# A change to a kernel

A Trainium2 kernel in Tile. Each change is traced through the code before it is run; then its result is given, and at the end why.

## The inputs

From the reference program:

~~~python
D_MODEL = 1024
BATCH = 1
SEQ = 256
DEPTH = 2
DEC_BATCH = 1
DEC_SEQ = 1024
PAST_LEN = 512
GRID_W = 64
N_MIXERS = 2
N_HY_LAYERS = (DEPTH + 1) // 2
N_S5_LAYERS = DEPTH // 2
D_FF = -(-8 * D_MODEL // (3 * 256)) * 256
EPS = 1e-6
POS_BASE = 10000.0
HY_ORDER = 2
HY_EMB = 33
HY_BANDS = (HY_EMB - 1) // 2
HY_FO = 64
HY_SHORT = 3
HY_TARGET = 1e-2
HY_FAST = 0.3
HY_SLOW = 1.5
S5_GROUP = 16
S5_G = D_MODEL // S5_GROUP
S5_P = 64
kernel_name = 'hyena_s5_prefix_diffusion_step'
_first_inputs = setup_inputs
_narrow_inputs = setup_inputs
~~~

The reference program's inputs, by name, type and shape:

~~~text
x_prompt: float32 [1, 256, 1024]
x_sample: float32 [1, 1024, 1024]
state_s5: float32 [1, 1, 2, 2, 64, 64]
c: float32 [1, 1024]
c_ctx: float32 [1024]
norm1_g: float32 [2, 1024]
norm2_g: float32 [2, 1024]
final_g: float32 [1024]
ada_w: float32 [2, 1024, 6144]
ada_b: float32 [2, 6144]
ffn_w13: float32 [2, 1024, 5632]
ffn_w2: float32 [2, 2816, 1024]
hy_in_w: float32 [1, 1024, 3072]
hy_in_b: float32 [1, 3072]
hy_conv_w: float32 [1, 3, 3072]
hy_conv_b: float32 [1, 3072]
hy_pe_w1: float32 [1, 33, 64]
hy_pe_b1: float32 [1, 64]
hy_pe_w2: float32 [1, 64, 64]
hy_pe_b2: float32 [1, 64]
hy_pe_w3: float32 [1, 64, 4096]
hy_freq: float32 [1, 64]
hy_fbias: float32 [1, 2, 1024]
hy_out_w: float32 [1, 1024, 1024]
hy_out_b: float32 [1, 1024]
s5_A_re: float32 [1, 2, 64, 64]
s5_A_im: float32 [1, 2, 64, 64]
s5_log_dt: float32 [1, 2, 64]
s5_B_re: float32 [1, 2, 64, 64, 16]
s5_B_im: float32 [1, 2, 64, 64, 16]
s5_C_re: float32 [1, 2, 64, 16, 64]
s5_C_im: float32 [1, 2, 64, 16, 64]
s5_D: float32 [1, 1024]
s5_glu_w: float32 [1, 1024, 2048]
s5_glu_b: float32 [1, 2048]
~~~

## The kernel

This version passes the check below. Parts that the changes do not touch are left out, as marked.

~~~python
from contextlib import ExitStack
import math
import numpy as np
import concourse.bass as bass
import concourse.tile as tile
from concourse import mybir
F32 = mybir.dt.float32
F32R = mybir.dt.float32r
I32 = mybir.dt.int32
AF = mybir.ActivationFunctionType
ALU = mybir.AluOpType
AX = mybir.AxisListType
PSUM = bass.MemoryType.PSUM
DRAM = bass.MemoryType.DRAM
D = 1024
KD = 8
FF = 2816
NF = FF // 128
TB = [512, 512, 256]
COND = [0, 0, 1]
EPS = 1e-6
class Ctx:
    pass
def split_weight(K, raw, hi, lo):
    K.nc.scalar.copy(hi, raw)
    K.nc.vector.tensor_tensor(out=lo, in0=raw, in1=hi.bitcast(F32), op=ALU.subtract)
def mm3(nc, ps, wh, wl, xh, xl, first, last):
# ... lines 28 to 38 stand in the diff
    nc.scalar.activation(out=sq, in_=x, func=AF.Square)
    nc.gpsimd.tensor_tensor(out=st, in0=st, in1=sq, op=ALU.add)
# ... lines 41 to 47 stand in the diff
def rms_factor(K, ps, tb, scratch):
    nc = K.nc
    r = K.st[tb]
    ms, t = scratch(TB[tb]), scratch(TB[tb])
    nc.scalar.activation(out=ms, in_=ps, func=AF.Identity, scale=1.0 / D, bias=K.eps)
    nc.scalar.activation(out=r, in_=ms, func=AF.Abs_reciprocal_sqrt)
    nc.vector.tensor_tensor(out=t, in0=r, in1=r, op=ALU.mult)
    nc.vector.scalar_tensor_tensor(out=t, in0=t, scalar=-0.5, in1=ms, op0=ALU.mult, op1=ALU.mult)
    nc.vector.scalar_tensor_tensor(out=r, in0=t, scalar=1.5, in1=r, op0=ALU.add, op1=ALU.mult)
def norm_split(w, K, tb, k, x, A, B, hi, lo):
    nc = K.nc
    ci = COND[tb]
    nc.vector.scalar_tensor_tensor(out=w, in0=x, scalar=A(k, ci), in1=K.st[tb], op0=ALU.mult, op1=ALU.mult)
    if tb == 0:
        nc.scalar.activation(out=hi, in_=w, func=AF.Identity, bias=B(k, ci))
        nc.vector.scalar_tensor_tensor(out=lo, in0=w, scalar=B(k, ci), in1=hi.bitcast(F32), op0=ALU.add, op1=ALU.subtract)
    else:
        nc.scalar.activation(out=w, in_=w, func=AF.Identity, bias=B(k, ci))
        nc.scalar.copy(hi, w)
        nc.gpsimd.tensor_tensor(out=lo, in0=w, in1=hi.bitcast(F32), op=ALU.subtract)
def gemm_pools(K, c):
    tc = K.tc
    hp = c.enter_context(tc.tile_pool(name="H", bufs=1, reuse_waits="tile"))
    K.H = [(hp.tile([128, KD, n], F32R, name=f"hh{i}"), hp.tile([128, KD, n], F32R, name=f"hl{i}")) for i, n in enumerate(TB)]
    K.rawp = c.enter_context(tc.tile_pool(name="raw", bufs=2, reuse_waits="tile"))
    K.wp = c.enter_context(tc.tile_pool(name="w", bufs=5, reuse_waits="tile"))
    K.np = c.enter_context(tc.tile_pool(name="nw", bufs=4, reuse_waits="tile"))
def load_w(K, src):
    raw = K.rawp.tile([128, KD, 128], F32, tag="raw", name="raw")
    K.nc.sync.dma_start(out=raw, in_=src)
    hi = K.wp.tile([128, KD, 128], F32R, tag="hi", name="hi")
    lo = K.wp.tile([128, KD, 128], F32R, tag="lo", name="lo")
    split_weight(K, raw, hi, lo)
    return hi, lo
def product(K, ws, tb):
    n = TB[tb]
    ps = [K.psum.tile([128, 512], F32, tag="ps", name="ps")[:, :n] for _ in ws]
    for k in range(KD):
        for p, w in zip(ps, ws):
            mm3(K.nc, p, w[0][:, k, :], w[1][:, k, :], K.H[tb][0][:, k, :], K.H[tb][1][:, k, :], k == 0, k == KD - 1)
    return ps
class Ffn:
    def __init__(self, K, mod, w13, w2):
        self.K, (self.A, self.B, self.G), self.w13, self.w2 = K, mod, w13, w2
        self.W, self.g = {}, {}
    def load(self, f):
        w2 = self.w2[f * 128:(f + 1) * 128, :].rearrange("p (k m) -> p k m", m=128)
        self.W[f] = [load_w(self.K, src) for src in (self.w13[f, :, 0], self.w13[f, :, 1], w2)]
    def prep(self, tb):
        K = self.K
        stat_r(K, tb, row(K.np))
        for k in range(KD):
            norm_split(row(K.np)(TB[tb]), K, tb, k, K.X[tb][:, k, :], self.A, self.B, K.H[tb][0][:, k, :], K.H[tb][1][:, k, :])
    def up(self, gp, f, tb):
        K, n = self.K, TB[tb]
        nc = K.nc
        ps = product(K, self.W[f][:2], tb)
        sa = row(K.np)(n)
        nc.scalar.activation(out=sa, in_=ps[0], func=AF.Silu)
        nc.vector.tensor_tensor(out=sa, in0=sa, in1=ps[1], op=ALU.mult)
        gh = gp.tile([128, 512], F32R, tag="gh", name="gh")[:, :n]
        gl = gp.tile([128, 512], F32R, tag="gl", name="gl")[:, :n]
# ... lines 110 to 126 stand in the diff
            steps = [(f, tb) for f in range(NF) for tb in range(3)]
            for i, (f, tb) in enumerate(steps):
# ... lines 129 to 139 stand in the diff
C1 = 6.28125
C2 = float(np.float32(TWO_PI - C1).view(np.uint32) & np.uint32(0xFFFFF000)) if False else 0.0019350051879882812
C3 = TWO_PI - C1 - C2
PI_S = 3.1415925
def reduce_2pi(K, eng, a, t):
    eng.tensor_scalar(out=t, in0=a, scalar1=1.0 / TWO_PI, scalar2=MAGIC, op0=ALU.mult, op1=ALU.add)
# ... lines 146 to 149 left out
def split(K, src, hi, lo):
    K.nc.scalar.copy(hi, src)
    K.nc.vector.tensor_tensor(out=lo, in0=src, in1=hi.bitcast(F32), op=ALU.subtract)
def ada_setup(K, io, p):
    nc = K.nc
    cs = p.tile([128, KD, 2], F32, name="cs")
    nc.sync.dma_start(out=cs, in_=io["condT"])
    K.cond = p.tile([128, KD, 32], F32, name="cond")
    nc.vector.memset(K.cond, 0.0)
    nc.scalar.activation(out=K.cond[:, :, 0:2], in_=cs, func=AF.Silu)
    K.sel = p.tile([128, 2], F32, name="sel")
    nc.sync.dma_start(out=K.sel, in_=io["sel"])
    K.adab = p.tile([128, 2, 48], F32, name="adab")
    nc.sync.dma_start(out=K.adab, in_=io["ada_bT"])
def ada_block(K, io, p, l, nb, bufs):
    nc = K.nc
    ps = K.psum.tile([128, 512], F32, tag="ps", name="ps")
    for half in range(2):
        w = p.tile([128, 4, 512], F32, tag="adaw", name="adaw", bufs=bufs)
        nc.sync.dma_start(out=w, in_=io["ada_w"][l, half * 512:half * 512 + 512, nb * 512:(nb + 1) * 512].rearrange("(k p) n -> p k n", p=128))
        for j in range(4):
            nc.tensor.matmul(ps[32 * j:32 * j + 32, :], K.cond[:, half * 4 + j, :], w[:, j, :], start=(half == 0), stop=(half == 1), tile_position=(0, 32 * j))
    ev = p.tile([128, 512], F32, tag="adae", name="adae", bufs=1)
    nc.scalar.copy(ev, ps)
    pm = K.psum.tile([128, 8], F32, tag="ps", name="pm")
# ... lines 175 to 177 left out
    nc.vector.tensor_tensor(out=m, in0=pm.rearrange("p (a b) -> p a b", b=2), in1=K.adab[:, l, nb * 4:nb * 4 + 4].unsqueeze(2).to_broadcast([128, 4, 2]), op=ALU.add)
    if nb in (3, 9):
        norm_scale(K, l, nb // 9)
def norm_scale(K, l, i):
    s = 1 + 3 * i
    K.nc.vector.scalar_tensor_tensor(
        out=K.An[l, i], in0=K.mod[l][:, s * 8:s * 8 + 8, :], scalar=1.0,
        in1=K.normg[:, l * 2 + i].unsqueeze(2).to_broadcast([128, 8, 2]), op0=ALU.add, op1=ALU.mult)
def ada_stream(K, io, p, cols):
    nc = K.nc
    left = {(l, i): 8 for l in range(2) for i in range(2)}
    W, EV = {}, {}
    def load(i):
        l, col = cols[i]
        W[i] = p.tile([128, KD, 128], F32, tag="adaw", name="adaw", bufs=2)
        nc.sync.dma_start(out=W[i], in_=io["ada_w"][l, :, col * 128:(col + 1) * 128].rearrange("(k p) n -> p k n", p=128))
    def first(i):
        w = W.pop(i)
        ps = K.psum.tile([128, 512], F32, tag="ps", name="ps")
        for k in range(KD):
            j = 32 * (k % 4)
            nc.tensor.matmul(ps[j:j + 32, :128], K.cond[:, k, :], w[:, k, :], start=(k < 4), stop=(k >= 4), tile_position=(0, j))
        EV[i] = p.tile([128, 128], F32, tag="adae", name="adae", bufs=2)
        nc.scalar.copy(EV[i], ps[:, :128])
    def second(i):
        l, col = cols[i]
        pm = K.psum.tile([128, 512], F32, tag="ps", name="pm")
        nc.tensor.matmul(pm[:, :2], EV.pop(i), K.sel, start=True, stop=True)
        nc.vector.tensor_tensor(out=K.mod[l][:, col, :], in0=pm[:, :2], in1=K.adab[:, l, col:col + 1].to_broadcast([128, 2]), op=ALU.add)
# ... lines 207 to 214 left out
    for i in range(n + 1):
        yield
        if i < n:
            first(i)
# ... lines 219 to 222 left out
def mod_cols(K, l, i):
    m = K.mod[l]
    A = lambda k, ci: K.An[l, i][:, k, ci:ci + 1]
    B = lambda k, ci: m[:, (3 * i) * 8 + k, ci:ci + 1]
    G = lambda k, ci: m[:, (3 * i + 2) * 8 + k, ci:ci + 1]
# ... lines 228 to 230 left out
CUT = 176
def load_f(K, io, c, side="left"):
    fp = c.enter_context(K.tc.tile_pool(name="F", bufs=1, side=side, reuse_waits="tile"))
    K.F = [fp.tile([128, LATW + CTXW], F32R, name=f"F{i}") for i in range(2)]
    for i in range(2):
        K.nc.gpsimd.dma_start(out=K.F[i], in_=io["F"][i])
# ... lines 237 to 240 left out
def filters(K, io):
    nc, tc = K.nc, K.tc
    V, P = nc.vector, nc.gpsimd
    ADD, SUB, MUL = ALU.add, ALU.subtract, ALU.mult
    with ExitStack() as c:
        wp = c.enter_context(tc.tile_pool(name="w3", bufs=1, reuse_waits="tile"))
        dp = c.enter_context(tc.tile_pool(name="dec", bufs=1, reuse_waits="tile"))
        hp = c.enter_context(tc.tile_pool(name="fhd", bufs=1, reuse_waits="tile"))
        cp = c.enter_context(tc.tile_pool(name="fc", bufs=1, reuse_waits="tile"))
        h2h = cp.tile([128, 1280], F32R, name="h2h")
        h2l = cp.tile([64, 1280], F32R, name="h2l")
        m3 = [cp.tile([128, M3W], F32R, name=f"m3{i}") for i in range(2)]
        W3, DEC, HD, ACC, SD, FB = {}, {}, {}, {}, {}, {}
        def load_db(db):
# ... lines 255 to 257 left out
            nc.scalar.copy(w, raw)
# ... lines 259 to 263 left out
        with ExitStack() as c2:
            p = c2.enter_context(tc.tile_pool(name="mlp", bufs=1, reuse_waits="tile"))
# ... lines 266 to 276 left out
            for lhs, rhs, M, dst, bc in ((w1, zT, 64, a1, 0), (w2, a1, 128, a2, 1)):
                o = 0
                for n in TB:
                    ps = K.psum.tile([128, 512], F32, tag="ps", name="ps")
                    nc.tensor.matmul(ps[:M, :n], lhs, rhs[:, o:o + n], start=True, stop=True)
                    V.tensor_scalar(out=dst[:, o:o + n], in0=ps[:M, :n], scalar1=bf[:M, bc:bc + 1], scalar2=bf[:M, 2:3], op0=ADD, op1=MUL)
# ... lines 283 to 286 left out
            nc.scalar.copy(h2h, a2)
# ... lines 288 to 290 left out
            x_stats(K, io, p, c2.enter_context(tc.tile_pool(name="xn", bufs=3, reuse_waits="tile")))
# ... lines 292 to 294 left out
        sp = c.enter_context(tc.tile_pool(name="fsd", bufs=6, reuse_waits="tile"))
        kp = c.enter_context(tc.tile_pool(name="fk", bufs=1, reuse_waits="tile"))
# ... lines 297 to 303 left out
        def gen(u, pr):
# ... lines 305 to 307 left out
            for i in range(2):
                tt = pr * 2 + i
                ps = K.psum.tile([128, 2, 256], F32, tag="ps", name="ps")
# ... lines 311 to 314 left out
                V.tensor_tensor(out=hd[:, i], in0=ps, in1=dec[:, tt:tt + 1, :].to_broadcast([128, 2, 256]), op=MUL)
# ... lines 316 to 320 left out
            else:
                ab = hp.tile([128, 2, 2, 256], F32, tag="ab", name="ab")
                nc.scalar.activation(out=ab, in_=hd, func=AF.Abs)
                P.tensor_tensor(out=ACC[u, L], in0=ACC[u, L], in1=ab, op=ADD)
        def fold(u, L):
            acc = ACC[u, L]
            P.tensor_tensor(out=acc[:, 0], in0=acc[:, 0], in1=acc[:, 1], op=ADD)
            P.tensor_tensor(out=acc[:, 0, 0], in0=acc[:, 0, 0], in1=acc[:, 0, 1], op=ADD)
        def norm(u, L):
# ... lines 330 to 332 left out
            ps = K.psum.tile([128, 512], F32, tag="ps", name="ps")
            nc.tensor.matmul(ps[0:1, 0:256], K.ones[:, 0:1], acc, start=True, stop=True)
            for ch in range(2):
                nc.tensor.matmul(ps[:, 256 + 2 * ch:258 + 2 * ch], acc[:, ch * 128:(ch + 1) * 128], K.ones[:, 0:2], start=True, stop=True)
            row = hp.tile([1, 256], F32, tag="row", name="row")
# ... lines 338 to 359 left out
        EV = {}
        def odd(u, kt, part):
            if part == 0:
                EV[u, kt, 1] = kp.tile([128, 2, 2, 256], F32, tag="Eo", name="Eo", bufs=2)
            ps = K.psum.tile([128, 2, 256], F32, tag="ps", name="ps")
            for h in range(2):
                if part == 0:
                    acc3(ps[:, h], [(lambda i, nt=nt, r=r: Fw(i, r, h, nt, kt), lambda i, nt=nt, r=r: S(u, i, h, r, nt)) for r in (1, 3) for nt in range(2)])
                else:
                    ri = 1 - h
# ... lines 370 to 376 left out
                ps = K.psum.tile([128, 2, 256], F32, tag="ps", name="ps")
# ... lines 378 to 398 left out
                ps = K.psum.tile([128, 2, 256], F32, tag="ps", name="ps")
# ... lines 400 to 452 left out
def x_stats(K, io, p, np_):
    nc = K.nc
    o = 0
    for tb, n in enumerate(TB):
        ps = K.psum.tile([128, 512], F32, tag="ps", name="ps")
        for k in range(KD):
# ... lines 459 to 470 left out
            sq = np_.tile([128, 512], F32, tag="nw", name="sq")
# ... lines 472 to 475 left out
def hyena_in(K, io):
    nc, tc = K.nc, K.tc
    A, B, _ = mod_cols(K, 0, 0)
    with ExitStack() as c:
        def operand(tb):
            p = c.enter_context(tc.tile_pool(name=f"hh{tb}", bufs=1, reuse_waits="tile"))
            return [p.tile([128, KD, TB[tb]], F32R, name=f"h{x}{tb}") for x in "hl"]
        H = [operand(0)]
        rp = c.enter_context(tc.tile_pool(name="hraw", bufs=2, reuse_waits="tile"))
        zp = c.enter_context(tc.tile_pool(name="hz", bufs=2, reuse_waits="tile"))
        hp = c.enter_context(tc.tile_pool(name="hc", bufs=1, reuse_waits="tile"))
        wp = c.enter_context(tc.tile_pool(name="hw", bufs=2, reuse_waits="tile"))
        H += [operand(1), operand(2)]
        sp = c.enter_context(tc.tile_pool(name="hs", bufs=1, reuse_waits="tile"))
# ... lines 490 to 497 left out
        for tb, n in enumerate(TB):
# ... lines 499 to 505 left out
            if tb == 0:
                W = load(0)
# ... lines 508 to 531 left out
            hl = [sp.tile([128, TT, 128], F32R if m < 8 else F32, tag=f"st{i}", name="st") for i in range(2 if m < 8 else 1)]
            for t0 in range(0, TT, 4):
                nt = min(4, TT - t0)
                ps = K.psum.tile([128, 4, 128], F32, tag="ps", name="ps")
# ... lines 536 to 545 left out
        for m in range(24):
# ... lines 547 to 549 left out
            for tb, n in enumerate(TB):
                ps = K.psum.tile([128, 512], F32, tag="ps", name="ps")
# ... lines 552 to 555 left out
                if tb == 0:
                    if m < 23:
                        W = load(m + 1)
# ... lines 559 to 563 left out
def hyena_core(K, io):
    nc, tc = K.nc, K.tc
    with ExitStack() as c:
        load_f(K, io, c, "right")
        vp = c.enter_context(tc.tile_pool(name="vr", bufs=1, side="right", reuse_waits="tile"))
        gp = c.enter_context(tc.tile_pool(name="G", bufs=1, reuse_waits="tile"))
        G = [gp.tile([128, LATW + CTXW], F32R, name=f"G{i}") for i in range(2)]
        pp = c.enter_context(tc.tile_pool(name="pl", bufs=4, reuse_waits="tile"))
        kp = c.enter_context(tc.tile_pool(name="kp", bufs=2, reuse_waits="tile"))
        zp = c.enter_context(tc.tile_pool(name="zp", bufs=1, reuse_waits="tile"))
        ADD, SUB, MUL = ALU.add, ALU.subtract, ALU.mult
        parts = [(nc.vector, slice(0, CUT)), (nc.gpsimd, slice(CUT, 256))]
        def pl(tag, n, bufs):
            return pp.tile([128, n // 256, 256], F32, tag=tag, name=tag, bufs=bufs)
        def fwd(vh, vl, ctx, kt):
            R = 2 if ctx else 4
# ... lines 580 to 584 left out
                    ps = K.psum.tile([128, 2, 256], F32, tag="ps", name="ps")
# ... lines 586 to 593 left out
        def point(E, Kt, ctx, between):
            R = 2 if ctx else 4
# ... lines 596 to 635 left out
        def split_hi(Z, ctx):
# ... lines 637 to 639 left out
            for eng, sl in parts:
                nc.scalar.copy(zh[:, :, sl], Z[:, :, sl])
            return zh, zl, Z
        def split_lo(eng, zh, zl, Z):
            sl = dict((e.engine, s) for e, s in parts)[eng.engine]
            eng.tensor_tensor(out=zl[:, :, sl], in0=Z[:, :, sl], in1=zh[:, :, sl].bitcast(F32), op=SUB)
        order = [(0, 0), (0, 1), (1, 0), (0, 2), (1, 1), (0, 3), (1, 2), (1, 3)]
        units = [(g, o, db, ctx, kt) for g, (o, db) in enumerate(order) for ctx, kt in ((False, 0), (False, 1), (True, 0))]
# ... lines 648 to 664 left out
        def load_k(u):
            g, o, db, ctx, kt = units[u]
            R = 2 if ctx else 4
            KT[u] = kp.tile([128, 2 * R, 256], F32, tag="K", name="K")
# ... lines 669 to 672 left out
        def inverse(u, zh, zl):
            g, o, db, ctx, kt = units[u]
            if ctx:
                ACC[g, 1] = [K.psum.tile([128, 2, 256], F32, tag="ps", name="ps")]
# ... lines 677 to 679 left out
            R, nts = (2, 1) if ctx else (4, 2)
            if o == 0:
                for r in range(R):
                    for nt in range(nts):
                        out = acc[0][:, r] if ctx else acc[r][:, nt]
                        for ri in range(2):
                            q = gcol(r, ri, kt, ctx) + nt * 128
                            first = ri == 0 and kt == 0 and nt == 0 and (r == 0 or not ctx)
                            last = ri == 1 and (r == 1 if ctx else kt == 1 and nt == 1)
                            mm3(nc, out, G[0][:, q:q + 128], G[1][:, q:q + 128], zh[:, 2 * r + ri], zl[:, 2 * r + ri], first, last)
                return
            w = 128 if ctx else 256
            for ch in range(2):
                zs = slice(ch * 128, ch * 128 + 128)
                for r in range(R):
                    out = acc[0][:, ch, r * 128:(r + 1) * 128] if ctx else acc[ch * 2 + r // 2][:, r % 2]
                    for ri in range(2):
                        q = gcol(r, ri, kt, ctx)
                        first = ri == 0 and kt == 0 and (r == ch == 0 if ctx else r % 2 == 0)
                        last = ri == 1 and (r == ch == 1 if ctx else kt == 1 and r % 2 == 1)
                        mm3(nc, out, zh[:, 2 * r + ri, zs], zl[:, 2 * r + ri, zs], G[0][:, q:q + w], G[1][:, q:q + w], first, last)
        def evac(u):
            g, o, db, ctx, kt = units[u]
            acc = ACC.pop((g, int(ctx)))
            if o == 0:
                for r, ps in enumerate(acc):
# ... lines 706 to 709 left out
            for ch in range(2):
                for i in range(1 if ctx else 2):
                    y = K.st[i if not ctx else ch]
                    nc.scalar.copy(y[:, :n], acc[0][:, ch] if ctx else acc[ch * 2 + i].rearrange("p a b -> p (a b)"))
# ... lines 714 to 747 left out
        for eng, _ in parts:
# ... lines 749 to 755 left out
def hyena_out(K, io, nxt):
    nc, tc = K.nc, K.tc
    _, _, g = mod_cols(K, 0, 0)
    with ExitStack() as c:
        sp = c.enter_context(tc.tile_pool(name="os", bufs=3, reuse_waits="tile"))
        W = {m: load_w(K, io["hy_outp"][m]) for m in range(3)}
        gb = sp.tile([128, KD, 2], F32, name="gb", bufs=1)
        nc.vector.tensor_tensor(out=gb, in0=K.mod[0][:, 16:24, :], in1=K.hyoutb.unsqueeze(2).to_broadcast([128, 8, 2]), op=ALU.mult)
        o = 0
        for tb, n in enumerate(TB):
            for k in range(KD):
# ... lines 767 to 774 left out
        for tb, n in enumerate(TB):
            nc.sync.dma_start(out=K.X[tb], in_=K.xp[:, :, o:o + n])
            o += n
            for k in range(KD):
                x = K.X[tb][:, k, :]
                nc.scalar.activation(out=x, in_=x, func=AF.Identity, bias=gb[:, k, COND[tb]:COND[tb] + 1])
        order = [(m, tb) for tb in range(3) for m in range(3)] + [(m, tb) for m in range(3, KD) for tb in range(3)]
        for m, tb in order:
            if tb == 0 and 0 < m < KD - 2:
                W[m + 2] = load_w(K, io["hy_outp"][m + 2])
            if (m, tb) == (KD - 1, 0):
                nxt.load(0)
            ps, = product(K, [W[m]], tb)
            x = K.X[tb][:, m, :]
            nc.vector.scalar_tensor_tensor(out=x, in0=ps, scalar=g(m, COND[tb]), in1=x, op0=ALU.mult, op1=ALU.add)
            stat_add(K, K.np, tb, x, m == 0)
            if m == KD - 1 and tb:
# ... lines 792 to 797 left out
    V = K.nc.vector
# ... lines 799 to 801 left out
    V.tensor_scalar(out=r, in0=x, scalar1=88.5, scalar2=-87.0, op0=ALU.min, op1=ALU.max)
    V.tensor_scalar(out=k, in0=r, scalar1=1.0 / LN2, scalar2=MAGIC, op0=ALU.mult, op1=ALU.add)
    V.tensor_scalar(out=k, in0=k, scalar1=MAGIC, scalar2=None, op0=ALU.subtract)
    for c in (LN2H, LN2L):
        V.scalar_tensor_tensor(out=r, in0=k, scalar=-c, in1=r, op0=ALU.mult, op1=ALU.add)
    V.tensor_scalar(out=p, in0=r, scalar1=1.0 / 40320, scalar2=None, op0=ALU.mult)
    for i in range(7, 1, -1):
        V.scalar_tensor_tensor(out=p, in0=p, scalar=1.0 / math.factorial(i), in1=r, op0=ALU.add, op1=ALU.mult)
    V.scalar_tensor_tensor(out=p, in0=p, scalar=1.0, in1=r, op0=ALU.add, op1=ALU.mult)
    V.tensor_scalar(out=k, in0=k, scalar1=8388608.0 + 127.0, scalar2=None, op0=ALU.add)
    V.tensor_scalar(out=k.bitcast(I32), in0=k.bitcast(I32), scalar1=23, scalar2=None, op0=ALU.logical_shift_left)
    V.scalar_tensor_tensor(out=out, in0=p, scalar=1.0, in1=k, op0=ALU.add, op1=ALU.mult)
# ... lines 814 to 822 left out
def s5_tables(K, io):
    nc, tc = K.nc, K.tc
    V, P = nc.vector, nc.gpsimd
    ADD, SUB, MUL = ALU.add, ALU.subtract, ALU.mult
    def TT_(eng, out, a, b, op):
        eng.tensor_tensor(out=out, in0=a, in1=b, op=op)
    pair = lambda x: (x[:, 0], x[:, 1])
    with ExitStack() as c:
        cp = c.enter_context(tc.tile_pool(name="s5c", bufs=1, side="right", reuse_waits="tile"))
        co = cp.tile([128, 2, 64], F32, name="co")
        pin = cp.tile([128, 2, 64, 8], F32, name="pin")
# ... lines 834 to 840 stand in the diff
            nc.sync.dma_start(out=a, in_=io["s5a"])
            ar, ai = a[:, 0], a[:, 1]
            t = lambda nm: p.tile([128, 64], F32, name=nm, tag=nm)
            dt, mag, ph, cs, sn, s1 = (t(x) for x in ("dt", "mag", "ph", "cs", "sn", "s1"))
            q = (t("q0"), t("q1"))
            exp_to(K, p, dt, a[:, 2], 64)
# ... lines 847 to 850 left out
            V.tensor_scalar(out=cs, in0=ph, scalar1=math.pi / 2, scalar2=None, op0=ADD)
# ... lines 852 to 854 left out
            TT_(V, K.rho, mag, mag, MUL)
            TT_(V, K.rho, K.rho, K.rho, MUL)
            TT_(V, K.rho, K.rho, K.rho, MUL)
            qq = p.tile([128, 2, 64], F32, name="qq")
            def unit(x):
                TT_(V, qq, x, x, MUL)
                TT_(V, qq[:, 0], qq[:, 0], qq[:, 1], ADD)
                V.tensor_scalar(out=qq[:, 0], in0=qq[:, 0], scalar1=-0.5, scalar2=1.5, op0=MUL, op1=ADD)
                TT_(V, x, x, qq[:, 0:1].to_broadcast([128, 2, 64]), MUL)
            def square(out, x):
# ... lines 865 to 867 left out
                unit(out)
            g_ = p.tile([128, 2, 2, 64], F32, name="gu")
            V.tensor_copy(out=g_[:, 0, 0], in_=cs)
            V.tensor_copy(out=g_[:, 0, 1], in_=sn)
            unit(g_[:, 0])
            square(g_[:, 1], g_[:, 0])
            square(g_[:, 0], g_[:, 1])
            square(K.u8, g_[:, 0])
            V.tensor_copy(out=pu[:, 0], in_=K.u8)
            for i in range(6):
# ... lines 878 to 892 stand in the diff
            TT_(V, pw[:, 1, 0], mag, cs, MUL)
            TT_(V, pw[:, 1, 1], mag, sn, MUL)
            u = p.tile([128, 8, 64], F32, name="u")
            w = p.tile([128, 8, 64], F32, name="w")
            planes = lambda x: (x[:, :, 0], x[:, :, 1])
            for n in (1, 2, 4):
                cmul(V, planes(pw[:, n + 1:2 * n + 1]), planes(pw[:, 1:n + 1]), planes(pw[:, n:n + 1].to_broadcast([128, n, 2, 64])), (u[:, :n], w[:, :n]))
# ... lines 900 to 904 left out
            TT_(V, dt, dt, mag, ADD)
# ... lines 906 to 910 left out
            for ri in range(2):
                V.tensor_copy(out=pin[0:64, ri], in_=r(pw[0:64, 7::-1])[:, ri])
                V.tensor_copy(out=pin[64:128, ri], in_=r(pw[64:128, 0:8])[:, ri])
            for h, x in ((slice(0, 64), pw[0:64, 1:9]), (slice(64, 128), pw[64:128, 8:0:-1])):
                cmul(V, pair(pout[h]), pair(r(x)), pair(K.u8[h].unsqueeze(3).to_broadcast([64, 2, 64, 8])),
                     [z[h].rearrange("p e g -> p g e") for z in (u, w)], conj=True)
        bp = c.enter_context(tc.tile_pool(name="s5b", bufs=1, side="right", reuse_waits="tile"))
# ... lines 918 to 925 left out
        for k in range(8):
# ... lines 927 to 932 left out
            P.tensor_scalar(out=Cn, in0=C, scalar1=-1.0, scalar2=None, op0=MUL)
            T1 = bp.tile([128, 4, 8, 16], F32, tag="T1", name="T1")
            T2 = bp.tile([128, 4, 8, 16], F32, tag="T2", name="T2")
            g = slice(k * 8, k * 8 + 8)
            cr, ci = (co[:, i, g].unsqueeze(2).to_broadcast([128, 8, 16]) for i in range(2))
            q1, q2 = (x.rearrange("p a g h -> p (a g) h")[:, :8] for x in (T1, T2))
            TT_(V, q1, B[:, 0], cr, MUL)
            TT_(V, q2, B[:, 1], ci, MUL)
            TT_(V, Bb[:, 0], q1, q2, SUB)
            TT_(V, q1, B[:, 1], cr, MUL)
            TT_(V, q2, B[:, 0], ci, MUL)
            TT_(V, Bb[:, 1], q1, q2, ADD)
            def spread(out, pw, m, mn):
                for a in (0, 4):
                    gs = slice(k * 8 + a, k * 8 + a + 4)
                    bm = lambda x: x[:, a:a + 4].unsqueeze(2).to_broadcast([128, 4, 8, 16])
                    bp_ = lambda x: x[:, gs].unsqueeze(3).to_broadcast([128, 4, 8, 16])
                    TT_(P, T1, bp_(pw[:, 0]), bm(m[:, 0]), MUL)
                    TT_(P, T2, bp_(pw[:, 1]), bm(m[:, 1]), MUL)
                    TT_(P, out[:, 0, a:a + 4], T1, T2, SUB)
                    TT_(P, T1, bp_(pw[:, 0]), bm(mn[:, 1]), MUL)
                    TT_(P, T2, bp_(pw[:, 1]), bm(mn[:, 0]), MUL)
                    TT_(P, out[:, 1, a:a + 4], T1, T2, ADD)
# ... lines 956 to 962 left out
            fl = lambda x: x.rearrange("p j h -> p (j h)")
            for g2 in range(4):
                ps = K.psum.tile([128, 2, 2, 128], F32, tag="ps", name="ps")
                for i in range(2):
                    for ri in range(2):
                        nc.tensor.transpose(ps[:, i, ri], fl(Ti[:, ri, g2 * 2 + i]), K.ident)
                tst = bp.tile([128, 2, 2, 128], F32, tag="tst", name="tst", bufs=2)
                nc.scalar.copy(tst, ps)
                nc.sync.dma_start(out=K.tin[k][:, g2 * 2:g2 * 2 + 2], in_=tst)
            ps = K.psum.tile([128, 8, 32], F32, tag="ps", name="ps")
            for gl in range(8):
                for ri in range(2):
                    nc.tensor.matmul(ps[:, gl], fl(Ti[:, ri, gl]), cbd[:, ri, gl], start=(ri == 0), stop=(ri == 1))
            nc.scalar.copy(kd[:, g], ps)
            ps = K.psum.tile([128, 8, 16], F32, tag="ps", name="ps")
# ... lines 978 to 981 left out
            V.scalar_tensor_tensor(out=f2(l0), in0=K.ident, scalar=Dv[:, k:k + 1], in1=f2(ps), op0=MUL, op1=ADD)
            TT_(V, l0, l0, msk.unsqueeze(2).to_broadcast([128, 8, 16]), MUL)
            l1 = bp.tile([128, 16], F32, tag="l1", name="l1", bufs=2)
            V.tensor_reduce(out=l1, in_=l0.rearrange("p g h -> p h g"), axis=AX.X, op=ADD)
            nc.sync.dma_start(out=K.kd[g, :, 7, :].rearrange("g h x -> (g h) x"), in_=l1)
            To = bp.tile([128, 2, 8, 8, 16], F32, tag="To", name="To")
            spread(To, pout, C, Cn)
# ... lines 989 to 995 stand in the diff
                    e = min(n, 32)
                    cmul(V, pair(W[:, :, :, n + a:n + a + e]), pair(W[:, :, :, a:a + e]),
                         pair(pu[:, i, :, g].unsqueeze(3).to_broadcast([128, 2, 8, e])), [x[:, :, :e] for x in t])
            nc.sync.dma_start(out=K.rot[k], in_=W)
            yield
        for j in range(7):
# ... lines 1002 to 1005 left out
WG = 162
def s5_scan(K, io, outs):
    nc, tc = K.nc, K.tc
    V, P, S_ = nc.vector, nc.gpsimd, nc.scalar
    ADD, SUB, MUL = ALU.add, ALU.subtract, ALU.mult
    A, B, _ = mod_cols(K, 1, 0)
    seg = ((0, slice(1, 129)), (1, slice(130, 162)))
    fl = lambda x: x.rearrange("p g c -> p (g c)")
    with ExitStack() as c:
        zp = c.enter_context(tc.tile_pool(name="sz", bufs=1, reuse_waits="tile"))
# ... lines 1016 to 1028 stand in the diff
        nc.sync.dma_start(out=q[0], in_=io["state"])
        tiny = [zp.tile([128, 64], F32, name=f"tiny{i}") for i in range(2)]
        pair = lambda x: (x[:, 0], x[:, 1])
        cmul(V, pair(hin), pair(q[0]), pair(K.u8), tiny)
        U, R, Y = {}, {}, {}
        def tmp(name):
            return tp.tile([128, 8, WG], F32, tag="t", name=name)
        def norm(k):
            h = tmp("h")
            P.memset(h[:, :, 0:130:129], 0.0)
            for tb, n in enumerate(TB):
# ... lines 1040 to 1045 left out
                    v = lambda x: x.rearrange("p (q c jj) -> p q c jj", q=2, jj=4)
                for i in range(2):
                    V.scalar_tensor_tensor(out=ov[:, i], in0=v(xv)[:, i], scalar=A(k, COND[tb]), in1=v(K.st[tb])[:, i], op0=MUL, op1=MUL)
            for ci, s in seg:
                S_.activation(out=h[:, :, s], in_=h[:, :, s], func=AF.Identity, bias=B(k, ci))
            S_.dma_start(out=K.ug[k].rearrange("j q c -> q j c"), in_=h)
        def enter(k):
            u = U[k] = up.tile([128, 8, WG], F32, tag="u", name="u")
            nc.sync.dma_start(out=fl(u), in_=K.ug[k].rearrange("j (h g) c -> (j h) (g c)", g=8))
            ti = up.tile([128, 8, 2, 128], F32, tag="w", name="ti")
# ... lines 1056 to 1064 stand in the diff
                n = g1 - g0
                gs = slice(g0, g1)
# ... lines 1067 to 1073 stand in the diff
                V.tensor_tensor(out=a[:, gs], in0=ps[1], in1=t[:, 1, gs], op=MUL)
            P.tensor_tensor(out=r[:, 0], in0=r[:, 0], in1=a, op=ADD)
# ... lines 1076 to 1096 stand in the diff
            P.tensor_tensor(out=b, in0=zr, in1=ti, op=MUL)
            V.tensor_tensor(out=hr, in0=zr, in1=tr, op=MUL)
            V.tensor_tensor(out=hi, in0=zi, in1=tr, op=MUL)
            V.tensor_tensor(out=hr, in0=hr, in1=a, op=SUB)
            P.tensor_tensor(out=hi, in0=hi, in1=b, op=ADD)
        def leave(k):
            u, h = U.pop(k), R.pop(k)
            wo = up.tile([128, 2, 8, 128], F32, tag="w", name="wo")
            nc.sync.dma_start(out=wo, in_=K.wout[k])
            it = up.tile([128, 8, 128], F32, tag="it", name="it", bufs=1)
            for j in range(8):
                nc.sync.dma_start(out=it[j * 16:j * 16 + 16], in_=K.kd[k * 8:k * 8 + 8, :, 7 - j:15 - j, :].rearrange("g h s x -> h g (s x)"))
            y = tmp("y")
            for g0, g1 in ((0, 3), (3, 6), (6, 8)):
                n = g1 - g0
                ps = K.psum.tile([128, 3, WG], F32, tag="ps", name="ps")
# ... lines 1113 to 1120 stand in the diff
        norm(1)
        for k in range(KD + 2):
            if k + 2 < KD:
                norm(k + 2)
            if k < KD:
                enter(k)
            if 0 < k <= KD:
# ... lines 1128 to 1130 left out
        cmul(V, pair(q[1]), pair(fin), pair(K.w31), tiny)
        nc.sync.dma_start(out=outs["state"], in_=q[1])
def s5_glu(K, io, nxt):
    nc, tc = K.nc, K.tc
    V = nc.vector
    _, _, g1 = mod_cols(K, 1, 0)
    with ExitStack() as c:
        yp = c.enter_context(tc.tile_pool(name="gy", bufs=2, reuse_waits="tile"))
        W = [load_w(K, io["glup"][s * 8]) for s in range(2)]
        for k in range(KD):
            y = yp.tile([128, 8, WG], F32, tag="y", name="y")
# ... lines 1142 to 1153 left out
        for m in range(KD):
            if m:
                W = [load_w(K, io["glup"][s * 8 + m]) for s in range(2)]
            if m == KD - 1:
                nxt.load(0)
            for tb, n in enumerate(TB):
                ps = product(K, W, tb)
# ... lines 1161 to 1169 left out
                stat_add(K, K.np, tb, x, m == 0)
                if m == KD - 1 and tb:
                    nxt.prep(tb - 1)
        nxt.prep(2)
def final_norm(K, outs, tb):
    nc = K.nc
    o, n = sum(TB[:tb]), TB[tb]
    stat_r(K, tb, row(K.np))
    for k in range(KD):
        x = K.X[tb][:, k, :]
        nc.vector.scalar_tensor_tensor(out=x, in0=x, scalar=K.normg[:, 4, k:k + 1], in1=K.st[tb], op0=ALU.mult, op1=ALU.mult)
# ... lines 1181 to 1184 left out
        self.pool, self.both, self.n = pool, True, 0
    def tile(self, shape, dt, tag, name):
        if tag == "ps" and self.both:
            self.n += 1
            tag = ("ps", "acc")[self.n % 2]
        return self.pool.tile(shape, dt, tag=tag, name=name)
def body(tc, io, outs, stop=None):
    nc = tc.nc
    K = Ctx()
    K.nc, K.tc = nc, tc
    with ExitStack() as c:
        K.psum = PsumPool(c.enter_context(tc.tile_pool(name="psum", bufs=4, space=PSUM)))
        cp = c.enter_context(tc.tile_pool(name="const", bufs=1, reuse_waits="tile"))
        dr = c.enter_context(tc.tile_pool(name="scratch", bufs=1, space=DRAM))
        def const(name, shape, dt=F32):
            t = cp.tile(shape, dt, name=name)
            nc.sync.dma_start(out=t, in_=io[name])
            return t
        K.ones = cp.tile([128, 128], F32, name="ones")
        nc.vector.memset(K.ones, 1.0)
        K.eps = cp.tile([128, 1], F32, name="eps")
        nc.vector.memset(K.eps, EPS)
        K.ident = const("ident", [128, 128])
        K.normg = const("normg", [128, 5, 8])
        K.pe1 = const("pe1", [128, 4, 16])
        K.pe2 = const("pe2", [128, 4, 4, 16])
        K.convw = const("convw", [128, 24, 4])
        K.hyinb = const("hyinb", [128, 24])
        K.hyoutb = const("hyoutb", [128, 8])
        K.mod = [cp.tile([128, 48, 2], F32, name=f"mod{l}") for l in range(2)]
        K.An = {(l, i): cp.tile([128, 8, 2], F32, name=f"an{l}{i}") for l in range(2) for i in range(2)}
        K.nrm = cp.tile([128, 2, 8, 2], F32, name="nrm")
        K.kspec = dr.tile([2, 4, 2, 128, 8, 256], F32, name="kspec")
        K.kspecx = dr.tile([2, 4, 128, 4, 256], F32, name="kspecx")
        K.vTh = dr.tile([4, 128, TT, 256], F32, name="vTh")
        K.vTl = dr.tile([4, 128, TT, 256], F32, name="vTl")
        K.x1T = dr.tile([4, 128, TT, 256], F32, name="x1T")
        K.x2 = dr.tile([8, 128, 1280], F32, name="x2")
        K.tin = dr.tile([8, 128, 8, 2, 128], F32, name="tin")
        K.wout = dr.tile([8, 128, 2, 8, 128], F32, name="wout")
        K.kd = dr.tile([64, 16, 15, 16], F32, name="kd")
        K.ug = dr.tile([8, 8, 128, WG], F32, name="ug")
# ... lines 1227 to 1232 stand in the diff
        K.st = [cp.tile([128, n], F32, name=f"st{i}") for i, n in enumerate(TB)]
        K.glub = const("glub", [128, 16])
        K.yv = dr.tile([128, 8, 1280], F32, name="yv")
        ada_setup(K, io, cp)
        filters(K, io)
        if stop == "fil":
            return
        hyena_in(K, io)
        K.psum.both = False
        hyena_core(K, io)
        K.psum.both = True
        xp = c.enter_context(tc.tile_pool(name="X", bufs=1, reuse_waits="tile"))
        K.X = [xp.tile([128, KD, n], F32, name=f"x{i}") for i, n in enumerate(TB)]
        def dump():
            o = 0
            for tb, n in enumerate(TB):
# ... lines 1249 to 1269 left out
def trig(L, R):
    n = L // R
    th = np.pi * (2 * np.arange(n) + 1) / (2 * L)
    t = R * np.arange(n)[None, :, None] + np.arange(R)[:, None, None]
# ... lines 1274 to 1280 left out
def class_order():
    lat = np.arange(1024).reshape(256, 4).T.reshape(-1)
    ctx = np.arange(256).reshape(128, 2).T.reshape(-1)
    return lat, ctx
def constants(pc):
# ... lines 1286 to 1296 left out
    for L, perm in ((1024, lat), (256, ctx)):
# ... lines 1298 to 1302 left out
        zs.append(z[perm])
        ds.append(np.exp(-t * deltas[None]).astype(f)[perm])
# ... lines 1305 to 1310 left out
    pe1 = emb(16).T[pc[:512]].reshape(4, 128, 16).transpose(1, 0, 2)
    pe2 = emb(64).T[pc[:512]].reshape(4, 128, 16, 4).transpose(1, 0, 3, 2)
# ... lines 1313 to 1316 left out
    r = dict(gmask=gmask, F=F, Fm3=Fm3, G=G, zT=z.T, decay=decay, pe1=pe1, pe2=pe2, sel=sel, ident=np.eye(128, dtype=f))
# ... lines 1318 to 1321 left out
def layout(i):
# ... lines 1323 to 1326 left out
    a["xT"] = x.T.reshape(8, 128, 1280).transpose(1, 0, 2)
# ... lines 1328 to 1356 left out
def restore(yT, state):
    lat, ctx = class_order()
    pc = np.arange(1024).reshape(8, 8, 16).transpose(0, 2, 1).reshape(-1)
    y = yT.transpose(1, 0, 2).reshape(1024, 1280).T
# ... lines 1361 to 1363 left out
    st = state.reshape(2, 64, 2, 64).transpose(0, 2, 3, 1)
    return yx[None], yl[None], np.ascontiguousarray(st)[None, None]
def kernel(**inputs):
# ... lines 1367 to 1370 left out
    io = {k[3:]: nc.dram_tensor(k, v.shape, mybir.dt.from_np(v.dtype), kind="ExternalInput").ap() for k, v in arrays.items()}
    outs = {
        "yT": nc.dram_tensor("out_yT", (128, 8, 1280), F32, kind="ExternalOutput").ap(),
        "state": nc.dram_tensor("out_state", (128, 2, 64), F32, kind="ExternalOutput").ap(),
# ... lines 1375 to 1379 left out
~~~

## The check

Each version is built for the chip and then run in the instruction-level simulator with its race detector on. The run must end, and the outputs must be finite and agree with the reference within bounds. A version can fail by a data race, a semaphore race, a deadlock, NaN or inf, wrong values, a read of memory that it has not written, or a refusal by the build. The simulator fills memory that was never written with NaN and refuses most reads of bytes that still belong to an earlier tile. Tile gives a tile its slot at its first write; tiles of one tag take their slots in the order in which the code first writes them, while other ready work may be reordered; a deadlock over slots is found when the kernel is built. The race detector takes semaphore waits and drains, with what follows from them, as order. Queue order serves between TensorE's matmuls and transposes, except in the row-tile case below; on another engine it does not order a compute instruction's write after an earlier compute instruction's read, whatever the distance. It also counts as data races, when nothing orders them, two engines on one PSUM bank and 32-partition quadrant, reads included; two matmuls from different row tiles of one tiling mode into one bank and quadrant; and two Pool instructions in which different Q7 cores both read or both write the same 16 partitions, the cores being counted from each operand's start partition. A wait on an engine's compute instruction covers its earlier compute instructions. Most reads of SBUF or PSUM bytes last written under another tensor's name are refused, padding included.

## Change 1, to the kernel above

~~~diff
--- before.py
+++ after.py
@@ -28,11 +28,17 @@
     nc.tensor.matmul(ps, wh, xh, start=first, stop=False)
     nc.tensor.matmul(ps, wh, xl, start=False, stop=False)
     nc.tensor.matmul(ps, wl, xh, start=False, stop=last)
-def stat_add(K, pool, tb, x, first):
+def stat_add(K, pool, tb, x, first, late=False):
     nc = K.nc
     st = K.st[tb]
     if first:
+        K.late[tb] = []
         nc.scalar.activation(out=st, in_=x, func=AF.Square)
+        return
+    if late:
+        sq = pool.tile([128, 512], F32, tag="late", name="sq", bufs=2)[:, :TB[tb]]
+        nc.scalar.activation(out=sq, in_=x, func=AF.Square)
+        K.late[tb].append(sq)
         return
     sq = pool.tile([128, 512], F32, tag="nw", name="sq")
     sq = sq[:, :TB[tb]]
@@ -41,7 +47,9 @@
 def stat_r(K, tb, scratch):
     n = TB[tb]
     ps = K.psum.tile([128, 512], F32, tag="ps", name="ps")
-    K.nc.tensor.matmul(ps[:, :n], K.ones, K.st[tb], start=True, stop=True)
+    parts = K.late[tb] + [K.st[tb]]
+    for i, x in enumerate(parts):
+        K.nc.tensor.matmul(ps[:, :n], K.ones, x, start=(i == 0), stop=(i == len(parts) - 1))
     rms_factor(K, ps[:, :n], tb, scratch)
 def row(pool):
     return lambda n: pool.tile([128, 512], F32, tag="nw", name="nw")[:, :n]
@@ -110,17 +118,19 @@
         nc.scalar.copy(gh, sa)
         nc.vector.tensor_tensor(out=gl, in0=sa, in1=gh.bitcast(F32), op=ALU.subtract)
         self.g[f, tb] = (gh, gl)
-    def down(self, f, tb):
+    def down(self, f, tb, hook=None):
         K, n = self.K, TB[tb]
         gh, gl = self.g.pop((f, tb))
         wh, wl = self.W[f][2]
         for d in range(KD):
+            if d == KD - 2 and hook:
+                hook()
             p = K.psum.tile([128, 512], F32, tag="ps", name="ps")[:, :n]
             mm3(K.nc, p, wh[:, d, :], wl[:, d, :], gh, gl, True, True)
             x = K.X[tb][:, d, :]
             K.nc.vector.scalar_tensor_tensor(out=x, in0=p, scalar=self.G(d, COND[tb]), in1=x, op0=ALU.mult, op1=ALU.add)
             if f == NF - 1:
-                stat_add(K, K.np, tb, x, d == 0)
+                stat_add(K, K.np, tb, x, d == 0, d >= KD - 2)
     def run(self, done):
         with ExitStack() as c:
             gp = c.enter_context(self.K.tc.tile_pool(name="fg", bufs=3, reuse_waits="tile"))
@@ -129,11 +139,11 @@
                 if tb == 0 and f:
                     self.load(f)
                 self.up(gp, f, tb)
+                if i == len(steps) - 1:
+                    done(0)
                 if i:
                     self.down(*steps[i - 1])
-            done(0)
-            self.down(*steps[-1])
-            done(1)
+            self.down(*steps[-1], hook=lambda: done(1))
             done(2)
 TWO_PI = 2.0 * math.pi
 MAGIC = 12582912.0
@@ -834,7 +844,6 @@
         pout = cp.tile([128, 2, 64, 8], F32, name="pout")
         kd = cp.tile([128, 64, 32], F32, name="kdt")
         pu = cp.tile([128, 7, 2, 64], F32, name="pu")
-        b0 = cp.tile([128, 2, 64], F32, name="b0")
         with ExitStack() as c2:
             p = c2.enter_context(tc.tile_pool(name="s5d", bufs=1, side="right", reuse_waits="tile"))
             a = p.tile([128, 3, 64], F32, name="a")
@@ -878,15 +887,11 @@
                 square(pu[:, i + 1], pu[:, i])
             yield
             prev = pu[:, 0]
-            for i in range(1, 7):
-                x = K.w31 if i == 4 else b0 if i == 6 else g_[:, i % 2]
+            for i in range(1, 5):
+                x = K.w31 if i == 4 else g_[:, i % 2]
                 cmul(V, pair(x), pair(prev), pair(pu[:, i]), q)
                 prev = x
             unit(K.w31)
-            unit(b0)
-            V.memset(b0[0:64, 0], 1.0)
-            V.memset(b0[0:64, 1], 0.0)
-            V.tensor_scalar(out=pu[64:128, :, 1], in0=pu[64:128, :, 1], scalar1=-1.0, scalar2=None, op0=MUL)
             pw = p.tile([128, 9, 2, 64], F32, name="pw")
             V.memset(pw[:, 0, 0], 1.0)
             V.memset(pw[:, 0, 1], 0.0)
@@ -989,7 +994,8 @@
             nc.sync.dma_start(out=K.wout[k], in_=To.rearrange("p r g j h -> p r g (j h)"))
             W = bp.tile([128, 2, 8, 128], F32, tag="W", name="W")
             t = [bp.tile([128, 8, 32], F32, tag=f"t{i}", name="t") for i in range(2)]
-            V.tensor_copy(out=W[:, :, :, 0], in_=b0[:, :, g])
+            V.memset(W[:, 0, :, 0], 1.0)
+            V.memset(W[:, 1, :, 0], 0.0)
             for i in range(7):
                 n = 1 << i
                 for a in range(0, n, 32):
@@ -1016,13 +1022,11 @@
         tp = c.enter_context(tc.tile_pool(name="st", bufs=6, reuse_waits="tile"))
         up = c.enter_context(tc.tile_pool(name="su", bufs=3, reuse_waits="tile"))
         T = [zp.tile([128, 2, 8, WG], F32, name=f"T{i}") for i in range(2)]
-        Z = [zp.tile([128, 2, 8 * WG + 2], F32, name=f"Z{i}") for i in range(2)]
+        Z = [zp.tile([128, 2, 8 * WG + 1], F32, name=f"Z{i}") for i in range(2)]
         D0 = zp.tile([128, 8, WG], F32, name="D0")
         for i in range(2):
             P.memset(T[i], 0.0)
-            P.memset(Z[i][0:64, :, 0:2], 0.0)
-            P.memset(Z[i][64:128, :, 8 * WG:8 * WG + 2], 0.0)
-        P.memset(D0[:, :, 0:130:129], 0.0)
+            P.memset(Z[i][:, :, 0:1], 0.0)
         fin = zp.tile([128, 2, 64], F32, name="fin")
         hin = zp.tile([128, 2, 64], F32, name="hin")
         q = [zp.tile([128, 2, 64], F32, name=f"q{i}") for i in range(2)]
@@ -1056,9 +1060,10 @@
             nc.sync.dma_start(out=ti, in_=K.tin[k])
             t = T[k % 2]
             for ri in range(2):
-                nc.sync.dma_start(out=t[:, ri, :, 1:129], in_=K.rot[k][:, ri])
+                nc.sync.dma_start(out=t[0:64, ri, :, 1:129], in_=K.rot[k][0:64, ri])
+                nc.sync.dma_start(out=t[64:128, ri, :, 33:161], in_=K.rot[k][64:128, ri])
             S_.copy(t[0:64, :, :, 130:162], t[0:64, :, :, 1:33])
-            S_.copy(t[64:128, :, :, 130:162], t[64:128, :, :, 97:129])
+            S_.copy(t[64:128, :, :, 0:32], t[64:128, :, :, 33:65])
             r = R[k] = up.tile([128, 2, 8, WG], F32, tag="R", name="R")
             a, b = tmp("a"), tmp("b")
             for g0, g1 in ((0, 3), (3, 6), (6, 8)):
@@ -1067,7 +1072,9 @@
                 ps = [K.psum.tile([128, 3, WG], F32, tag="ps", name="ps")[:, :n] for _ in range(2)]
                 for ri in range(2):
                     for i in range(n):
-                        nc.tensor.matmul(ps[ri][:, i], ti[:, g0 + i, ri], u[:, g0 + i], start=True, stop=True)
+                        v = u[:, g0 + i]
+                        nc.tensor.matmul(ps[ri][0:64, i], ti[:, g0 + i, ri, 0:64], v, start=True, stop=True, tile_position=(0, 0))
+                        nc.tensor.matmul(ps[ri][64:128, i], ti[:, g0 + i, ri, 64:128], v[:, ::-1], start=True, stop=True, tile_position=(0, 64))
                 V.tensor_tensor(out=r[:, 0, gs], in0=ps[0], in1=t[:, 0, gs], op=MUL)
                 V.tensor_tensor(out=b[:, gs], in0=ps[0], in1=t[:, 1, gs], op=MUL)
                 V.tensor_tensor(out=r[:, 1, gs], in0=ps[1], in1=t[:, 0, gs], op=MUL)
@@ -1076,21 +1083,19 @@
             P.tensor_tensor(out=r[:, 1], in0=r[:, 1], in1=b, op=SUB)
             g = slice(k * 8, k * 8 + 8)
             S_.copy(r[0:64, :, :, 0], hin[0:64, :, g])
-            S_.copy(r[64:128, :, :, 129], hin[64:128, :, g])
+            S_.copy(r[64:128, :, :, 32], hin[64:128, :, g])
         def scan(k):
             r, z, t = R[k], Z[k % 2], T[k % 2]
             g = slice(k * 8, k * 8 + 8)
             N = 8 * WG
-            for ci, s in seg:
-                S_.copy(D0[:, :, s], K.rho[:, g].unsqueeze(2).to_broadcast([128, 8, s.stop - s.start]))
-            d = fl(D0)
+            S_.copy(D0, K.rho[:, g].unsqueeze(2).to_broadcast([128, 8, WG]))
+            P.memset(D0[0:64, :, 0:130:129], 0.0)
+            P.memset(D0[64:128, :, 32:162:129], 0.0)
             for ri in range(2):
-                x = fl(r[:, ri])
-                V.tensor_tensor_scan(out=z[0:64, ri, 2:N + 2], data0=d[0:64], data1=x[0:64], initial=0.0, op0=MUL, op1=ADD)
-                V.tensor_tensor_scan(out=z[64:128, ri, 0:N][:, ::-1], data0=d[64:128, ::-1], data1=x[64:128, ::-1], initial=0.0, op0=MUL, op1=ADD)
-            S_.copy(fin[0:64, :, g], z[0:64, :, 1 + WG:2 + N:WG])
-            S_.copy(fin[64:128, :, g], z[64:128, :, 130:N:WG])
-            zr, zi = (z[:, ri, 1:N + 1] for ri in range(2))
+                V.tensor_tensor_scan(out=z[:, ri, 1:N + 1], data0=fl(D0), data1=fl(r[:, ri]), initial=0.0, op0=MUL, op1=ADD)
+            S_.copy(fin[0:64, :, g], z[0:64, :, WG:N + 1:WG])
+            S_.copy(fin[64:128, :, g], z[64:128, :, 32:N:WG])
+            zr, zi = (z[:, ri, 0:N] for ri in range(2))
             a, b = fl(tmp("c")), fl(tmp("d"))
             tr, ti, hr, hi = fl(t[:, 0]), fl(t[:, 1]), fl(r[:, 0]), fl(r[:, 1])
             P.tensor_tensor(out=a, in0=zi, in1=ti, op=MUL)
@@ -1113,8 +1118,9 @@
                 for i in range(n):
                     gl = g0 + i
                     nc.tensor.matmul(ps[:, i], it[:, gl], u[:, gl], start=True, stop=False)
-                    nc.tensor.matmul(ps[:, i], wo[:, 0, gl], h[:, 0, gl], start=False, stop=False)
-                    nc.tensor.matmul(ps[:, i], wo[:, 1, gl], h[:, 1, gl], start=False, stop=True)
+                    for ri in range(2):
+                        nc.tensor.matmul(ps[:, i], wo[0:64, ri, gl], h[0:64, ri, gl], start=False, stop=False)
+                        nc.tensor.matmul(ps[:, i], wo[64:128, ri, gl], h[64:128, ri, gl, ::-1], start=False, stop=(ri == 1))
                 S_.activation(out=y[:, g0:g1], in_=ps[:, :n], func=AF.Gelu_apprx_tanh)
             S_.dma_start(out=K.yg[k].rearrange("j (h g) c -> (j h) (g c)", g=8), in_=fl(y))
         norm(0)
@@ -1227,6 +1233,7 @@
         K.yg = dr.tile([8, 8, 128, WG], F32, name="yg")
         K.rot = dr.tile([8, 128, 2, 8, 128], F32, name="rot")
         K.xp = dr.tile([128, 8, 1280], F32, name="xp")
+        K.late = {}
         K.rho = cp.tile([128, 64], F32, name="rho")
         K.u8 = cp.tile([128, 2, 64], F32, name="u8")
         K.w31 = cp.tile([128, 2, 64], F32, name="w31")
~~~

### Trace

1. Hunks in order.
- `stat_add`: new `late` path, tag "late" with `bufs=2` in `K.np`, list `K.late[tb]`.
- `stat_r`: one PSUM group over `K.late[tb] + [K.st[tb]]`.
- `down`: `hook` at `d == KD - 2`; `late` for d = 6, 7.
- `run`: `done(0)` moves before `down(*steps[i - 1])` of the last trip; `done(1)` becomes the hook.
- `s5_tables`: `b0` and the sign flip of `pu[64:128]` removed; `W[..., 0]` set by memsets.
- `s5_scan` setup: `Z` is 8·WG+1 wide; one memset of column 0.
- `enter`: `T` loaded per partition half; matmuls split into column tiles (0,0) and (0,64); `hin` goes to column 32.
- `scan`: `D0` rewritten each k; one forward scan on 128 partitions; new `fin` indices.
- `leave`: `wo`·`h` matmuls split into partitions 0:64 and 64:128, both writing `ps[:, i]`.
- `body`: `K.late = {}`.

2. Is `done(0)` called after its statistic exists? There are 66 steps: 63 = (21,0), 64 = (21,1), 65 = (21,2). Trip 64 runs `down(21,0)`, which resets `K.late[0]` at d = 0 and appends A6, A7. Trip 65 runs `up(21,2)`, `done(0)`, `down(21,1)`. So `stat_r(0)` finds two late tiles and `K.st[0]` holding d = 0..5: all eight squares are summed.

3. Do the two "late" slots deadlock? First writes come in the order A6, A7, B6, B7, C6, C7.
- B6 needs A6's slot, released by the matmul in `done(0)`, traced before `down(21,1)`.
- C6 needs B6's slot, released by `done(1)`, which the hook traces at d = 6 of `down(21,2)`, before C6's `Square`.
- C6 and C7 are read by `done(2)`.

Each release precedes the write that needs it, so no cycle forms.

4. Stale lists? `hyena_out` and `s5_glu` call `stat_add(..., m == 0)`, which empties `K.late[tb]` before their `prep`. `x_stats` calls `rms_factor` or `stat_r` in left-out lines; its printed `ps` at the head of the loop shows it holds its own accumulator. If `done(0)` is a `prep`, it overwrites `K.H[0]`, last read by `up(21,0)` on trip 63. The callers of `run` are left out.

5. Space: "late" adds 2 × 512 × 4 = 4096 bytes per partition to `K.np`. The total of the live pools cannot be formed from the printed lines. `b0` frees 512 bytes in another phase.

6. Tables. `range(1, 5)` leaves the chain to `K.w31` at i = 4 unchanged. `W` column 0 is 1+0i, and the doubling loop fills columns 1..127, so `K.rot[k]` holds u^c on all partitions and is fully written. `b0` had one reader, also removed.

7. `T` layout. Lower half: columns 1..128 and 130..161, zeros at 0 and 129. Upper half: DMA into 33..160, copy into 0..31 from 33..64; columns 32 and 161 keep the memset zero. Under `v[:, ::-1]` column c maps to 161−c: context 130..161 goes to 31..0, gap 129 to 32, latent 1..128 to 160..33, gap 0 to 161. The layouts agree, and both segments start at u^0.

8. `enter` matmuls. Stationary `ti[:, g0+i, ri, 0:64]` is K = 128, M = 64, output on partitions 0:64 at tile (0,0); the second writes 64:128 at (0,64). Output start equals column position, as the Trainium skill's "TensorE: Matmul & The Clock Gate" requires. `ps` is 3 × 162 × 4 = 1944 bytes, inside one bank. Both carry `start=True` as single matmuls on different quadrants (0–1 and 2–3) and share row position 0. Later starts clear bits only; data of i = 0, 1 stay readable. Whether the builder accepts a negative step on a moving operand, the Trainium skill does not say.

9. `scan`. `D0` is zero at 0 and 129 below, at 32 and 161 above: `32:162:129` yields 32, 161.
- Upper group gl+1 starts at column 0 from the state at column 161, which is 0·prev + r[161]; r[161] = ps·t[161] = 0, with `u` column 0 coming from the memset `h[:, :, 0:130:129]`. The context starts from zero.
- Column 32 loads `hin`.
- z index = flat+1. Lower `fin`: 162, 324 … 1296, eight items, flat column 161. Upper: 32, 194 … 1166, eight items, column 31, the end of the context.
- `z[:, ri, 0:N]` reads index 0, written by the memset.

The scan's inputs both start at partition 0. The two Pool memsets on `D0` touch partitions 0–63 and 64–127, disjoint; Tile orders both after the ScalarE copy and the previous scan's reads.

10. `leave` matmuls for gl = 0, all into `ps[:, 0]`, 128 partitions × 162 columns of one bank:
- m1: `it[:, gl]`, K = 128, `start=True`.
- m2: `wo[0:64, 0, gl]`, `h[0:64, ...]`: K = 64, operands start at partition 0.
- m3: `wo[64:128, 0, gl]`, `h[64:128, ..., ::-1]`: K = 64, operands start at partition 64.
- m4, m5: the same pair for ri = 1.

The same skill page says the row position follows the operands' start partition, so m2 is row tile 0 and m3 row tile 64, both with a 64 × 128 tile shape. M = 128, so both write all four quadrants of the same bank and the same columns.

11. Does anything order m2 and m3? They are neighbours on TensorE. Tile gives two TensorE instructions queue order only, and the check states that queue order does not serve across row tiles. No drain, semaphore or separate PSUM tile stands between them in the printed loop. The Trainium skill's "PSUM — Partial Sum Buffer" states that different row tiles cannot use one bank at the same time, that software must synchronise them, and that the measured result is a collision error. The waits m3 may carry concern `wo` and `h`, written by DMA, Pool and VectorE, not TensorE's completion of m2. The pairs m3/m4 and m4/m5 repeat the conflict, for each of 8 groups and each k. The old lines contracted over all 128 partitions and had no row tiles.

12. Arithmetic of that group: 64+64 rows sum to the former contraction, and the second reversal returns upper `h` to forward columns. No value fault is seen, so the race stands alone.

13. Weighing. The slot order, indices and first writes close in steps 2–9. Two build questions stay open, the 4096 extra bytes and the reversed moving operand; neither is shown to fail, and a refusal would come earlier if it did. The conflict of steps 10–11 is present on every schedule, first at `leave(0)`, gl = 0. The forecast is a data race: two row tiles writing one PSUM bank and quadrant.

Verdict before the run: it fails with a data race (chance of passing: 6 in 100).

### Result

The version failed with a data race.

~~~text
PsumBankConflict: PSUM bank conflict (core 0): PE WRITE(ps_20455) and the earlier PE WRITE(ps_20455) both use PSUM bank 6, partitions 0-31, and nothing orders them: the earlier instruction is PE instruction #11885 and engine PE is only synchronized with PE instructions through #11850. PSUM collision: two Tensor Engine matmuls from different row tiles (stationary operands at SBUF partitions 0 and 64, tiling mode 64x128) write the same PSUM bank quadrant (partitions 0-127 and 0-127) without ordering. The PE array runs different row tiles of one tiling mode concurrently; on trn2 this is NRT error 1004 (PSUM_COLLISION) at 4 or more fp32 columns per matmul and silently wrong sums at 1-2 columns.
Prior Instruction I-20457 :  PE Matmult wait:S[DVE_49]>=2741 out=[dt.float32@ps_20455_set:[[486, 128], [1, 162]]] in=[dt.float32@R_20200_set:[[2592, 64], [1, 162]], dt.float32@wo_20443_set:[[2048, 64], [1, 128]]] start_tensor_calc=False stop_tensor_calc=False tile_size=(64, 128) tile_position=(0, 0) 
Current Instruction I-20458 :  PE Matmult out=[dt.float32@ps_20455_set:[[486, 128], [1, 162]]] in=[dt.float32@R_20200_set+166049:[[2592, 64], [-1, 162]], dt.float32@wo_20443_set+131072:[[2048, 64], [1, 128]]] start_tensor_calc=False stop_tensor_calc=False tile_size=(64, 128) tile_position=(64, 0) 
~~~

## Trying a fix

Steps 10 and 11 found this fault: I-20457 and I-20458 are m2 and m3, stationary operands at partitions 0 and 64, mode 64x128, one `ps_20455` in bank 6. The upper half needs its own PSUM tile and a sum outside PSUM, which keeps the reversed read.

~~~diff
--- before.py
+++ after.py
@@ -1116,11 +1116,14 @@
                 n = g1 - g0
                 ps = K.psum.tile([128, 3, WG], F32, tag="ps", name="ps")
+                pv = K.psum.tile([128, 3, WG], F32, tag="ps", name="pv")
                 for i in range(n):
                     gl = g0 + i
                     nc.tensor.matmul(ps[:, i], it[:, gl], u[:, gl], start=True, stop=False)
                     for ri in range(2):
-                        nc.tensor.matmul(ps[:, i], wo[0:64, ri, gl], h[0:64, ri, gl], start=False, stop=False)
-                        nc.tensor.matmul(ps[:, i], wo[64:128, ri, gl], h[64:128, ri, gl, ::-1], start=False, stop=(ri == 1))
-                S_.activation(out=y[:, g0:g1], in_=ps[:, :n], func=AF.Gelu_apprx_tanh)
+                        nc.tensor.matmul(ps[:, i], wo[0:64, ri, gl], h[0:64, ri, gl], start=False, stop=(ri == 1))
+                        nc.tensor.matmul(pv[:, i], wo[64:128, ri, gl], h[64:128, ri, gl, ::-1], start=(ri == 0), stop=(ri == 1))
+                S_.copy(y[:, g0:g1], pv[:, :n])
+                V.tensor_tensor(out=y[:, g0:g1], in0=y[:, g0:g1], in1=ps[:, :n], op=ALU.add)
+                S_.activation(out=y[:, g0:g1], in_=y[:, g0:g1], func=AF.Gelu_apprx_tanh)
             S_.dma_start(out=K.yg[k].rearrange("j (h g) c -> (j h) (g c)", g=8), in_=fl(y))
         norm(0)
~~~

Two live tiles never share a bank, so row tiles 0 and 64 no longer meet. Each takes 1944 of 2048 bytes, one from each tag of four slots, and SBUF does not grow. VectorE reads only one PSUM operand. The main risk is a hidden Pool race: the memset of `D0[64:128]` counts its cores from partition 64, so a full-width Pool instruction scheduled beside it could conflict. Chance of passing: 77 in 100.

The patched version passed the check.

The run confirms that separate `ps` and `pv` close the conflict; it was in the simulator, not on a chip. The patch cures the fault and keeps both halves and the reversed read. It gives up one accumulation in PSUM: each chunk takes a second slot, and a ScalarE copy and a VectorE add join the halves. The Pool conflict feared in the forecast was not reported. `enter` splits by column tile into separate quadrants and needs no mending.

## Why change 1 failed

The Trainium skill's "PSUM — Partial Sum Buffer" gives the rule: different row tiles may not use one bank at the same time, software must synchronise them, and a collision was measured as error 1004 at four or more fp32 columns. With 162 columns a chip run would likely be harmed too (not run). Before the change `wo[:, 0, gl]` contracted over all 128 partitions, so the group had no row tiles and queue order served.

The trace in hindsight. Steps 10 and 11 decided it, with the right pair and the right rule.

Step 4 is loose in "`x_stats` calls `rms_factor` or `stat_r`": `stat_r` now looks up `K.late[tb]`, and `K.late` is an empty dict until a `stat_add` with `first`. `x_stats` holds its own `ps`, so it likely calls only `rms_factor`. That step rested on left-out lines, as did what it said of the callers of `run`.

The runs settle both build doubts of step 13: the 4096 bytes of "late" fitted, and the reversed moving operand was built (`[-1, 162]` in I-20458). The patched version keeps both and passed, which bears out the slot order of step 3 and the scan indices of step 9 in the simulator. Step 9 found the two memsets on `D0` disjoint but did not count their Q7 cores; the run reported no conflict there. No second fault showed.

To carry over. When a change splits a matmul's contraction by partition range, check the start partition of each part's operands: parts starting at 0 and 64 are different row tiles, and if they have one tiling mode and write one PSUM bank and quadrant, TensorE queue order does not separate them.
